# A change to a kernel

A Trainium2 kernel in Tile for eight cores. Each change is traced through the code before it is run; then its result is given, and at the end why.

## The inputs

From the reference program:

~~~python
D_MODEL = 1024
BATCH = 1
SEQ = 256
DEPTH = 2
GRID_W = 64
HEAD_DIM = 64
RMS_EPS = 1e-6
NEG_INF = -1e30
Q_BLOCK = 128
A_HEADS = 4
NA_ROWS_MAX = 8
NA_COLS = 16
B_HEADS = 4
DILATED_BRANCHES = ((128, 1), (512, 4), (2048, 16))
C_HEADS = 8
C_KV_HEADS = 2
ROPE_THETA = 10000.0
A_W = A_HEADS * HEAD_DIM
B_W = B_HEADS * HEAD_DIM
C_W = C_HEADS * HEAD_DIM
C_KV_W = C_KV_HEADS * HEAD_DIM
MIX_W = A_W + B_W + C_W
IN_SPLITS = (A_W, A_W, A_W, B_W, B_W, B_W, C_W, C_KV_W, C_KV_W)
IN_COLS = sum(IN_SPLITS)
N_GROUPS = 4
EXPERTS_PER_GROUP = 8
N_EXPERTS = N_GROUPS * EXPERTS_PER_GROUP
TOP_K_IN_GROUP = 2
D_EXPERT = 512
MOE_BLOCK = 256
kernel_name = "hybrid_na_dilated_gqa_hiermoe_encoder"
_drawn_inputs = setup_float32
def setup_float32(seed: int = 0) -> dict:
    key = jax.random.key(0)
    ks = jax.random.split(key, 16)
    f32 = jnp.float32
    nrm = jax.random.normal
    return {
        "x": nrm(ks[0], (BATCH, SEQ, D_MODEL), f32),
        "norm1_g": 1.0 + 0.05 * nrm(ks[1], (DEPTH, D_MODEL), f32),
        "w_in": nrm(ks[2], (DEPTH, D_MODEL, IN_COLS), f32) * D_MODEL ** -0.5,
        "qk_norm_g": 1.0 + 0.05 * nrm(ks[3], (DEPTH, 3, 2, HEAD_DIM), f32),
        "na_rpb": 0.1 * nrm(ks[4], (DEPTH, A_HEADS, 2 * NA_ROWS_MAX - 1, 2 * NA_COLS - 1), f32),
        "mix_norm_g": 1.0 + 0.05 * nrm(ks[5], (DEPTH, MIX_W), f32),
        "w_out": nrm(ks[6], (DEPTH, MIX_W, D_MODEL), f32) * MIX_W ** -0.5,
        "norm2_g": 1.0 + 0.05 * nrm(ks[7], (DEPTH, D_MODEL), f32),
        "w_router_group": nrm(ks[8], (DEPTH, D_MODEL, N_GROUPS), f32) * D_MODEL ** -0.5,
        "b_router_group": 0.01 * nrm(ks[9], (DEPTH, N_GROUPS), f32),
        "w_router_expert": nrm(ks[10], (DEPTH, D_MODEL, N_EXPERTS), f32) * D_MODEL ** -0.5,
        "b_router_expert": 0.01 * nrm(ks[11], (DEPTH, N_EXPERTS), f32),
        "w_gate": nrm(ks[12], (DEPTH, N_EXPERTS, D_MODEL, D_EXPERT), f32) * D_MODEL ** -0.5,
        "w_up": nrm(ks[13], (DEPTH, N_EXPERTS, D_MODEL, D_EXPERT), f32) * D_MODEL ** -0.5,
        "w_down": nrm(ks[14], (DEPTH, N_EXPERTS, D_EXPERT, D_MODEL), f32) * D_EXPERT ** -0.5,
    }
def setup_float32(seed=0):
    import zlib
    import numpy as np
    out = dict(_drawn_inputs(seed))
    spreads = {}
    factors = {'b_router_group': 5.938, 'b_router_expert': 3.823}
    for name, (base, spread) in spreads.items():
        noise = np.random.default_rng([zlib.crc32(name.encode()), seed]).standard_normal(out[name].shape)
        drawn = base * np.exp(spread * noise) if base else spread * noise
        out[name] = jnp.asarray(drawn.astype(out[name].dtype))
    for name, factor in factors.items():
        out[name] = (out[name] * factor).astype(out[name].dtype)
    return out
def setup_inputs():
    return {k: jnp.asarray(v).astype(jnp.bfloat16) for k, v in setup_float32(0).items()}
~~~

## The kernel

This version passes the check below. Parts that the changes do not touch are left out, as marked.

~~~python
import contextlib
import ml_dtypes
import numpy as np
import concourse.bass as bass
import concourse.tile as tile
from concourse import mybir
BF = mybir.dt.bfloat16
F32 = mybir.dt.float32
I32 = mybir.dt.int32
U32 = mybir.dt.uint32
ALU = mybir.AluOpType
ACT = mybir.ActivationFunctionType
X = mybir.AxisListType.X
XY = mybir.AxisListType.XY
ALLC = ("core_a", "core_b", "hbm")
ENG4 = (mybir.EngineType.PE, mybir.EngineType.Activation, mybir.EngineType.DVE, mybir.EngineType.Pool)
PUMP = ((12, 8, 35, 1), (2, 13, 7, 99))
W1 = (21, 0)
PAD = (14, 0)
GROUPS = [list(range(8))]
EPS = 1e-6
CAP = 96
def input_shard_spec():
    return {
        "x": (None, None, ALLC),
        "norm1_g": (None, ALLC),
        "norm2_g": (None, ALLC),
        "w_out": (None, None, ALLC),
        "w_router_group": (None, ALLC, None),
        "w_router_expert": (None, ALLC, None),
        "w_gate": (None, ALLC, None, None),
        "w_up": (None, ALLC, None, None),
        "w_down": (None, ALLC, None, None),
    }
def _pack(cols, dt):
    off, out, o = {}, [], 0
    for k, v in cols.items():
        off[k] = (o, v.shape[1])
        o += v.shape[1]
        out.append(np.broadcast_to(v, (128, v.shape[1])))
    return np.concatenate(out, 1).astype(dt), off
def _const_f32():
    p = np.arange(128)
    cols = {}
    n_freq = 16
    inv = 10000.0 ** (-np.arange(n_freq) / n_freq)
    cos = np.zeros((128, 2, 2, 2, 16))
    sin = np.zeros((128, 2, 2, 2, 16))
    for j in range(2):
        t = 128 * j + p
        for ax, pos in enumerate((t // 64, t % 64)):
            ang = pos[:, None].astype(np.float32) * inv[None].astype(np.float32)
            cos[:, j, ax, 0] = cos[:, j, ax, 1] = np.cos(ang)
            sin[:, j, ax, 0] = -np.sin(ang)
            sin[:, j, ax, 1] = np.sin(ang)
    cols["cos"] = cos.reshape(128, 128)
    cols["sin"] = sin.reshape(128, 128)
    return _pack(cols, np.float32)
def _const_bf():
    p = np.arange(128)
    cols = {}
    cols["ident"] = np.eye(128)
    cols["tri"] = (p[:, None] < p[None, :]).astype(np.float32)
    cols["ones"] = np.ones((128, 128))
    cols["iota"] = np.arange(288.0)[None]
    return _pack(cols, ml_dtypes.bfloat16)
def _core_tables():
# ... lines 68 to 70 left out
    for core in range(8):
        for j in range(2):
            q = 128 * j + p
            if core < 4:
# ... lines 75 to 78 left out
                b = np.where(ok, 0.0, -1e30)
            else:
                h = core - 4
                slope = 2.0 ** (-8.0 * (h + 1) / 4)
# ... lines 83 to 90 left out
    for core in range(4):
        for hh in range(2):
            for u in range(64):
                flip[core, 64 * hh + 63 - u, 64 * hh + u] = 1.0
    full = np.concatenate([tabs.reshape(8, 128, 1024), flip], 2).astype(ml_dtypes.bfloat16)
    iot = np.zeros((8, 128, 8), np.uint32)
# ... lines 97 to 100 left out
def kernel(tc, ins, outs):
# ... lines 102 to 110 left out
    with contextlib.ExitStack() as ctx:
        const = ctx.enter_context(tc.sbuf_pool(name="const", bufs=1))
        wexp = ctx.enter_context(tc.sbuf_pool(name="wexp", bufs=5))
        wattn = ctx.enter_context(tc.sbuf_pool(name="wattn", bufs=2))
        ex = ctx.enter_context(tc.sbuf_pool(name="ex", bufs=1))
        sb = ctx.enter_context(tc.sbuf_pool(name="sb", bufs=1))
        sm = ctx.enter_context(tc.sbuf_pool(name="sm", bufs=1))
        psm = ctx.enter_context(tc.psum_pool(name="psm", bufs=4))
        psg = ctx.enter_context(tc.psum_pool(name="psg", bufs=1))
        pst = ctx.enter_context(tc.psum_pool(name="pst", bufs=2))
        gub = [psg.tile([128, 512], F32, name=f"gub{i}") for i in range(2)]
        for g in gub:
            nc.vector.memset(g[:], 0.0)
        def mmt(shape, dt=F32, name="mmt"):
            return psm.tile(shape, dt, tag="mm", name=name)
        def tt(shape, dt=F32, name="tt"):
            return pst.tile(shape, dt, tag="t", name=name)
        cf = const.tile([128, cf_np.shape[1]], F32, name="cf")
        cb = const.tile([128, cb_np.shape[1]], BF, name="cb")
        def CF(k):
            o, n = cf_off[k]
            return cf[:, o:o + n]
        def CB(k):
            o, n = cb_off[k]
            return cb[:, o:o + n]
        ident = CB("ident")
        xin = const.tile([128, 2, 128], BF, name="xin")
# ... lines 138 to 140 left out
        gnb = const.tile([128, 4], BF, name="gnb")
# ... lines 142 to 146 left out
        def after(i, name):
            tc.add_manual_dep(i.ins, name, mybir.DependencyInfo(mybir.DependencyClass.Sync, mybir.DependencyReason.DATA), reason="pace")
        def small(out, in_):
            small_q.append((out, in_))
        last = [None]
        def flush(n=99):
            for o, i_ in small_q[:n]:
                last[0] = nc.sync.dma_start(out=o, in_=i_)
            del small_q[:n]
        def bulk(out, in_, pace=True):
            i = nc.sync.dma_start(out=out, in_=in_)
            if gate[0] is not None:
                after(i, gate[0])
                gate[0] = None
            if pace and len(bulk_q) >= depth[0]:
                after(i, bulk_q[-depth[0]].ins.name)
            bulk_q.append(i)
            flush(1)
        win_t, wout_t, gqk_t, rp_t, wr_t, rb_t, g2_t = [], [], [], [], [], [], []
        def load_win(l):
            win = wattn.tile([128, 8, 384], BF, name="win", bufs=1)
            win_t.append(win)
            w = ins["w_in"][l].rearrange("(k p) n -> p k n", p=128)
            ab = (pid // 4) * 768 + (pid % 4) * 64
            starts = [ab, pid * 64 + 1536, ab + 256, (pid // 4) * 64 + 2048, ab + 512, (pid // 4) * 64 + 2176]
            for i, s in enumerate(starts):
                bulk(win[:, :, 64 * i:64 * i + 64], w[:, :, bass.ds(s, 64)], pace=l > 0)
                yield
        def load_small(l):
            gq = wattn.tile([128, 4, 64], BF, name="gq")
# ... lines 177 to 180 left out
            rp = wattn.tile([128, 2, 256], BF, name="rp")
            for r in range(4):
                off = l * 1860 + (pid % 4) * 465 + ((7 - r) * 31 + 15 - 63)
                a = bass.AP(tensor=ins["na_rpb"], offset=off, ap=[[1, 64], [31, 4], [1, 64]])
                hh = r % 2
                small(rp[64 * hh:64 * hh + 64, r // 2, :].rearrange("p (a b) -> p a b", a=4), a)
            rp_t.append(rp)
        def load_small2(l):
            wrb = wattn.tile([128, 36], BF, name="wrb")
# ... lines 190 to 192 left out
            rbb = wattn.tile([128, 40], BF, name="rbb")
# ... lines 194 to 197 left out
            g2 = wattn.tile([128, 128], BF, name="g2")
            small(g2[:], ins["norm2_g"][l:l + 1, :].broadcast_to([128, 128]))
            g2_t.append(g2)
        def load_wout(l):
            wo = wattn.tile([128, 8, 128], BF, name="wo")
            wout_t.append(wo)
            for s in range(2):
                bulk(wo[64 * s:64 * s + 64, :, :], ins["w_out"][l, 512 * s:512 * s + 512, :].rearrange("(r d) n -> d r n", d=64))
                yield
        wts = [[[None] * 3 for _ in range(4)] for _ in range(2)]
        def load_w(l, e, kind, halves=False):
            name = ("wg", "wu", "wd")[kind]
            dst = wexp.tile([128, 4, 1024] if kind == 2 else [128, 8, 512], BF, name=name)
            wts[l][e][kind] = dst
            kk = dst.shape[1]
            v = ins[("w_gate", "w_up", "w_down")[kind]][l, e].rearrange("(k p) n -> p k n", p=128)
            for hh in range(4):
                ks, ns = slice(hh * kk // 4, (hh + 1) * kk // 4), slice(None)
                if halves:
                    ks, ns = slice(2 * (hh % 2), 2 * (hh % 2) + 2), slice(512 * (hh // 2), 512 * (hh // 2) + 512)
                bulk(dst[:, ks, ns], v[:, ks, ns])
                yield
        def stream():
            yield from load_wout(0)
            load_small2(0)
            for e in range(4):
                for kind in range(2):
                    yield from load_w(0, e, kind)
            for _ in zip(*[load_w(0, e, 2, True) for e in range(4)]):
                for _ in range(4):
                    yield
# ... lines 229 to 234 left out
            for e in range(1, 4):
                for kind in range(2):
                    yield from load_w(1, e, kind)
            for _ in zip(*[load_w(1, e, 2, True) for e in range(1, 4)]):
                for _ in range(3):
                    yield
        pieces = stream()
        def pump(n, ins_=None, d=5):
            depth[0] = d
            if ins_ is not None:
                gate[0] = ins_.ins.name
            for _ in range(n):
                if next(pieces, pieces) is pieces:
                    assert not small_q
                    break
        tab = const.tile([128, 1152], BF, name="tab")
        flip = tab[:, 1024:1152]
        iot = const.tile([128, 8], U32, name="iot")
        mg = const.tile([128, 2], BF, name="mg")
# ... lines 254 to 273 left out
        small(iot[:], iot_d[bass.ds(pid, 1)].rearrange("o p a -> (o p) a"))
        pump(PUMP[0][0])
        rel = const.tile([128, 1], F32, name="rel")
        blk = const.tile([128, 2], F32, name="blk")
# ... lines 278 to 280 left out
        nhalf = const.tile([128, 8], F32, name="nhalf")
        nc.vector.memset(nhalf[:], -0.5)
        gn = const.tile([128, 4], F32, name="gn")
        mgf = const.tile([128, 2], F32, name="mgf")
        hTall = ex.tile([128, 8, 256], BF, name="hTall")
        OTall = ex.tile([128, 8, 256], BF, name="OTall")
        h2all = ex.tile([128, 8, 256], BF, name="h2all")
        yrc = [ex.tile([128, 8, 128], BF, name=f"yrc{j}") for j in range(2)]
        lga = [ex.tile([128, 8, 82], F32, name="lga")] * 2
        s1a = [ex.tile([128, 9, 2], F32, name=f"s1a{l}") for l in range(2)]
        for l in range(2):
            nc.vector.memset(s1a[l][:, 8], EPS)
        s2a = [ex.tile([128, 8, 4], F32, name=f"s2a{l}") for l in range(2)]
# ... lines 294 to 297 left out
        AG = "R p f -> S p R f"
        x2 = sb.tile([128, 2, 128], F32, name="x2")
        neg1 = const.tile([128, 2], F32, name="neg1")
        nc.vector.memset(neg1[:], -1.0)
        eps2 = const.tile([128, 2, 2], F32, name="eps2")
        nc.vector.memset(eps2[:, :, 0], EPS / 4)
        nc.vector.memset(eps2[:, :, 1], EPS / 8)
        with tc.collective(replica_groups=GROUPS, shared_outs=[t[:] for t in shared] + [t[:, 0:8] for t in s1a] + hTj + OTj, sems=23) as cc, \
                tc.manual_schedule(engines={*ENG4, mybir.EngineType.SP}):
            sems = cc.sems
            def send(dst, src, sem):
                cc.remote_dma_broadcast_einops(dst, src, remote_sem=sem, repeat=AG)
            def recv(dst, sem):
                cc.wait_inc(sem, 16, acquire=[dst])
            def powm(r, v, shape):
                nh = nhalf[:, 0:int(np.prod(shape[1:]))]
                if len(shape) == 3:
                    nh = nh.rearrange("p (a b) -> p a b", a=shape[1])
                nc.gpsimd.tensor_tensor(r, v, nh, ALU.pow)
            def warm(n, early=False):
                src = xin[:].rearrange("p a b -> p (a b)") if early else cb[:, 0:384]
                for _ in range(n):
                    nc.tensor.matmul(gub[0][:, 0:src.shape[1]], lhsT=ident, rhs=src, start=True, stop=True)
            iw = sb.tile([128, 2, 136], BF, name="iw")
            identf = sb.tile([128, 128], F32, name="identf")
# ... lines 323 to 325 left out
            def gain_tables(l, engs):
                eng = engs[0]
                gq = gqk_t[l]
                gtab = sb.tile([128, 2, 4, 64], F32, name="gtab")
                gsin = sb.tile([128, 2, 2, 64], F32, name="gsin")
                gs = sb.tile([128, 4, 64], F32, name="gs")
                eng.tensor_scalar(gs[:, 0:2, :], gq[:, 0:2, :], 0.125, None, ALU.mult)
                eng.tensor_copy(gs[:, 2:4, :], gq[:, 2:4, :])
                gc = gs[:, 1:4:2, :]
                gv = gc.rearrange("p q (a s f) -> p q a s f", a=2, s=2)
                for j in range(2):
                    eng = engs[j]
                    eng.tensor_copy(gtab[:, j, 0:4:2, :], gs[:, 0:4:2, :])
                    eng.tensor_tensor(gtab[:, j, 1:4:2, :], gc,
                                            CF("cos")[:, 64 * j:64 * j + 64].unsqueeze(1).broadcast_to([128, 2, 64]), ALU.mult)
                    sv = CF("sin")[:, 64 * j:64 * j + 64].rearrange("p (a s f) -> p a s f", a=2, s=2)
                    ov = gsin[:, j].rearrange("p q (a s f) -> p q a s f", a=2, s=2)
                    for s in range(2):
                        eng.tensor_tensor(ov[:, :, :, s, :], gv[:, :, :, 1 - s, :],
                                                sv[:, :, s, :].unsqueeze(1).broadcast_to([128, 2, 2, 16]), ALU.mult)
                tabs.append((gtab, gsin))
            x1T = None
            for l in range(2):
                S = sems[10 * l:10 * l + 10]
                xgT = sb.tile([128, 256], BF, name="xgT")
                ss1 = sm.tile([128, 2], F32, name="ss1")
                if l == 0:
# ... lines 353 to 357 left out
                    for j in range(2):
                        js = slice(128 * j, 128 * j + 128)
                        nc.vector.tensor_scalar(xgT[:, js], pxf[:, js], gn[:, 0:1], None, ALU.mult)
                        send(hTj[j], xgT[:, js], S[8 * j])
                    nc.gpsimd.tensor_copy(x2[:], xin[:])
                else:
                    for j in range(2):
                        recv(yrc[j][:], Sp[6 + j])
                        js = slice(128 * j, 128 * j + 128)
                        if j == 0:
                            pxs = sm.tile([128, 128], F32, name="pxs", tag="junk")
                            nc.vector.tensor_reduce(pxs[:], yrc[0][:].rearrange("p r t -> p t r"), X, ALU.add)
                        else:
                            pxs = mmt([128, 128], name="px")
                            for R in range(8):
                                nc.tensor.matmul(pxs[:], lhsT=ident, rhs=yrc[1][:, R, :], start=(R == 0), stop=(R == 7))
                        i = nc.vector.scalar_tensor_tensor(xgT[:, js], pxs[:], gn[:, 1:2], x1gT[:, js], ALU.mult, ALU.add)
                        send(hTj[j], xgT[:, js], S[8 * j])
                    pump(PUMP[1][0], i, 2)
                    x2 = sb.tile([128, 2, 128], F32, name="x2")
                    for j in range(2):
# ... lines 379 to 382 left out
                for j in range(2):
                    jk1 = sm.tile([128, 128], F32, name="jk1", tag="junk")
                    nc.scalar.activation(jk1[:], (x2 if l else xin)[:, j], ACT.Square, scale=1.0 / 32, accum_out=ss1[:, j:j + 1])
                send(s1a[l][:, 0:8], ss1[:], S[1])
                if l:
                    pump(PUMP[1][1], nc.gpsimd.memset(rel[:], 0.0))
                warm(W1[l], l == 0)
                pps, sqs = [], []
                for j in range(2):
                    recv(hTj[j], S[8 * j])
                    pp = mmt([128, 256], name="proj")
                    for R in range(8):
                        nc.tensor.matmul(pp[:], lhsT=hTj[j][:, R, :], rhs=win_t[l][:, R, 0:256],
# ... lines 396 to 398 left out
                for j in range(2):
                    for R in range(8):
                        nc.tensor.matmul(pv_[:, j], lhsT=hTj[j][:, R, :], rhs=win_t[l][:, R, 256:384],
                                         start=(R == 0), stop=(R == 7))
                sca = [mmt([128, 256], name=f"scA{j}") for j in range(2)]
                for j in range(2):
                    nc.tensor.matmul(sca[j][:], lhsT=ident, rhs=tab[:, 256 * j:256 * j + 256], start=True, stop=False)
# ... lines 406 to 409 left out
                v1 = sm.tile([128, 2], F32, name="v1")
                ev1 = sm.tile([128, 2], F32, name="ev1")
                i = nc.vector.tensor_reduce(v1[:], s1a[l][:].rearrange("p r j -> p j r"), X, ALU.add)
                nc.vector.tensor_scalar(ev1[:], v1[:], EPS, None, ALU.mult)
                r1 = sm.tile([128, 2], F32, name="r1")
                powm(r1[:], v1[:], [128, 2])
# ... lines 416 to 418 left out
                qkT = sb.tile([128, 2, 2, 128], BF, name="qkT")
                V = sb.tile([128, 2, 128], BF, name="V")
                r4s, uns = [], []
                def norm_a(j):
                    sq = sm.tile([128, 4, 64], F32, name="sqp", tag="s1k", bufs=4)
                    nc.scalar.activation(sq[:].rearrange("p a b -> p (a b)"), pps[j][:, 0:256], ACT.Square)
                    ss4 = sm.tile([128, 4], F32, name="ss4", bufs=2)
                    nc.vector.tensor_reduce(ss4[:], sq[:], X, ALU.add)
                    r4 = sm.tile([128, 4], F32, name="r4", bufs=2)
                    r4v = sm.tile([128, 4], F32, name="r4v", bufs=2)
                    nc.vector.tensor_scalar(r4v[:], ss4[:], 1.0 / 64, ev1[:, j:j + 1], ALU.mult, ALU.add)
                    powm(r4[:], r4v[:], [128, 4])
                    r4s.append(r4)
                def rope(j):
                    un = sm.tile([128, 4, 64], F32, name="un", tag="s1k", bufs=4)
                    ppv = pps[j][:, 0:256].rearrange("p (i d) -> p i d", i=4)
                    nc.vector.tensor_tensor(un[:], ppv, gtab[:, j], ALU.mult)
                    cs = sm.tile([128, 2, 64], F32, name="cs", bufs=2)
                    pv = ppv[:, 1:4:2, :].rearrange("p q (a s f) -> p q a s f", a=2, s=2)
                    csv = cs[:].rearrange("p q (a s f) -> p q a s f", a=2, s=2)
                    gsv = gsin[:, j].rearrange("p q (a s f) -> p q a s f", a=2, s=2)
                    for s in range(2):
                        nc.vector.tensor_tensor(csv[:, :, :, s, :], pv[:, :, :, 1 - s, :], gsv[:, :, :, s, :], ALU.mult)
                    uns.append((un, cs))
                def rope_add(j):
                    un, cs = uns[j]
                    nc.vector.tensor_tensor(un[:, 1:4:2, :], un[:, 1:4:2, :], cs[:], ALU.add)
                def norm_b(j):
                    qk = sm.tile([128, 4, 64], BF, name="qk", bufs=2)
                    nc.vector.tensor_tensor(qk[:], uns[j][0][:], r4s[j][:].unsqueeze(2).broadcast_to([128, 4, 64]), ALU.mult)
                    pq = tt([128, 2, 128], BF, name="pq")
                    for i in range(2):
                        nc.tensor.transpose(pq[:, i, :], qk[:].rearrange("p a b -> p (a b)")[:, 128 * i:128 * i + 128], ident)
                    return pq
# ... lines 453 to 458 left out
                for j in range(2):
                    nc.scalar.activation(V[:, j, :], pv_[:, j], ACT.Copy, scale=r1[:, j:j + 1])
                pq = norm_b(0)
                nc.scalar.copy(qkT[:, :, 0, :], pq[:])
# ... lines 463 to 467 left out
                warm(2)
                scc = [mmt([128, 256], name=f"scC{j}") for j in range(2)]
                sc = [sca[0][:], sca[1][:], scc[0][:], scc[1][:]]
                for s in range(2):
# ... lines 472 to 475 left out
                nm = sm.tile([128, 4], F32, name="nm")
                lsum = sm.tile([128, 4], F32, name="lsum")
                rl = sm.tile([128, 4], F32, name="rl")
                PP = sb.tile([128, 2048], BF, name="PP", tag="A4")
                P = PP[:, 0:1024].rearrange("p (a b) -> p a b", a=4)
                PT = PP[:, 1024:2048].rearrange("p (a b c) -> p a b c", a=4, b=2)
# ... lines 482 to 487 left out
                OT = sb.tile([128, 256], BF, name="OT")
                sqo = sb.tile([128, 256], F32, name="sq1")
                ptps, ops = [], []
                for j in range(2):
                    ptp = tt([128, 2, 2, 128], BF, name="ptp")
                    for s in range(2):
                        i = 2 * s + j
                        if i:
                            nc.vector.reciprocal(rl[:, i:i + 1], lsum[:, i:i + 1])
                        nc.vector.tensor_scalar(P[:, i, :], P[:, i, :], rl[:, i:i + 1], None, ALU.mult)
                        for jk in range(2):
                            nc.tensor.transpose(ptp[:, s, jk, :], P[:, i, 128 * jk:128 * jk + 128], ident)
# ... lines 500 to 502 left out
                for j in range(2):
                    op = mmt([128, 128], name=f"op{j}")
                    for s in range(2):
                        for jk in range(2):
# ... lines 507 to 511 left out
                for j in range(2):
                    nc.scalar.activation(OT[:, 128 * j:128 * j + 128], ops[j][:], ACT.Copy, scale=mgf[:, l:l + 1])
                    send(OTj[j], OT[:, 128 * j:128 * j + 128], S[2 + 7 * j])
                for j in range(2):
# ... lines 516 to 520 left out
                sso = sm.tile([128, 4], F32, name="sso")
                i = nc.vector.tensor_tensor(sso[:].rearrange("p (a b) -> p a b", a=2), pso[:], eps2[:], ALU.add)
                send(s2a[l][:], sso[:], S[3])
                pump(PUMP[l][l + 1], i)
                if l == 0:
                    nc.gpsimd.tensor_copy(gn[:, 2:4], gnb[:, 2:4])
                wrg = sm.tile([128, 40], F32, name="wrg")
                nc.gpsimd.memset(wrg[:], 0.0)
                nc.gpsimd.tensor_scalar(wrg[:, 0:4], wr_t[l][:, 0:4], gn[:, 2 + l:3 + l], None, ALU.mult)
                nc.gpsimd.tensor_scalar(wrg[:, 8:40], wr_t[l][:, 4:36], gn[:, 2 + l:3 + l], None, ALU.mult)
                warm(8)
                accab = mmt([128, 2, 2, 128], name="accab")
                accc = mmt([128, 2, 128], name="accc")
                for j in range(2):
                    recv(OTj[j], S[2 + 7 * j])
# ... lines 536 to 542 left out
                gv_ = sm.tile([128, 2, 3], F32, name="gv")
# ... lines 544 to 547 left out
                rg = sm.tile([128, 2, 3], F32, name="rg")
                for j in range(2):
                    powm(rg[:, j], gv_[:, j], [128, 3])
                x1 = sb.tile([128, 2, 128], F32, name="x1")
                ta = sm.tile([128, 2, 128], F32, name="ta", tag="s1k", bufs=4)
                tb = sm.tile([128, 2, 128], F32, name="tb", tag="s1k", bufs=4)
                tcc = sm.tile([128, 2, 128], F32, name="tcc", tag="s1k", bufs=4)
                h2u = sb.tile([128, 2, 128], BF, name="h2u")
                lgp = sm.tile([128, 2, 41], F32, name="lgp")
                junk = sm.tile([128, 128], F32, name="junk")
                px1 = tt([128, 256], name="px1")
                x1T = sb.tile([128, 256], F32, name="x1T")
                for j in range(2):
                    nc.scalar.activation(tcc[:, j], accc[:, j], ACT.Copy, scale=rg[:, j, 2:3])
                def x1_a(j):
                    nc.vector.scalar_tensor_tensor(ta[:, j], accab[:, j, 0], rg[:, j, 0:1], x2[:, j], ALU.mult, ALU.add)
                def x1_b(j):
                    nc.vector.scalar_tensor_tensor(tb[:, j], accab[:, j, 1], rg[:, j, 1:2], ta[:, j], ALU.mult, ALU.add)
                def x1_c(j):
                    nc.vector.tensor_tensor(x1[:, j], tcc[:, j], tb[:, j], ALU.add)
# ... lines 568 to 572 left out
                x1_c(1)
                nc.vector.tensor_tensor(h2u[:], x1[:], g2_t[l][:].unsqueeze(1).broadcast_to([128, 2, 128]), ALU.mult)
                pl = tt([128, 2, 40], name="pl")
                for j in range(2):
                    nc.tensor.transpose(px1[:, 128 * j:128 * j + 128], x1[:, j], identf[:])
                    nc.scalar.copy(x1T[:, 128 * j:128 * j + 128], px1[:, 128 * j:128 * j + 128])
                    nc.scalar.activation(junk[:], x1[:, j], ACT.Square, scale=1.0 / 32, accum_out=lgp[:, j, 40:41])
                for j in range(2):
                    nc.tensor.matmul(pl[:, j, :], lhsT=x1T[:, 128 * j:128 * j + 128], rhs=wrg[:], start=True, stop=True)
# ... lines 582 to 588 left out
                v2 = sm.tile([128, 2], F32, name="v2")
                i = nc.vector.tensor_reduce(v2[:], lgv[:, :, 40, :], X, ALU.add)
                pump(PUMP[l][l + 2], i, 5)
                r2 = sm.tile([128, 2], F32, name="r2")
                powm(r2[:], v2[:], [128, 2])
                lgs = sm.tile([128, 2, 40], F32, name="lgs")
                nc.vector.tensor_reduce(lgs[:], lgv[:, :, 0:40, :], X, ALU.add)
                recv(h2all[:], S[4])
                h2nt = sb.tile([128, 2048], BF, name="h2n", tag="A4")
                h2n = h2nt[:].rearrange("p (j r c) -> p j r c", j=2, r=8)
                for j in range(2):
                    nc.scalar.activation(h2n[:, j], h2all[:, :, 128 * j:128 * j + 128], ACT.Copy, scale=r2[:, j:j + 1])
                lg = sm.tile([128, 2, 40], F32, name="lg")
                for j in range(2):
                    nc.vector.scalar_tensor_tensor(lg[:, j], lgs[:, j], r2[:, j:j + 1], rb_t[l][:], ALU.mult, ALU.add)
                g8v = sm.tile([128, 2, 8], F32, name="g8v")
                g8i = sm.tile([128, 2, 8], U32, name="g8i")
# ... lines 606 to 609 left out
                pen = sm.tile([128, 2, 4], F32, name="pen")
                nc.vector.tensor_tensor(pen[:], iot[:, 4:8].unsqueeze(1).broadcast_to([128, 2, 4]),
                                        g8i[:, :, 0:1].broadcast_to([128, 2, 4]), ALU.not_equal)
                em = sm.tile([128, 2, 4, 8], F32, name="em")
                nc.vector.scalar_tensor_tensor(em[:], pen[:].unsqueeze(3).broadcast_to([128, 2, 4, 8]), -1e30,
                                               lg[:, :, 8:40].rearrange("p j (a b) -> p j a b", a=4), ALU.mult, ALU.add)
                emf = em[:].rearrange("p j a b -> p j (a b)")
                e8v = sm.tile([128, 2, 8], F32, name="e8v")
                e8i = sm.tile([128, 2, 8], U32, name="e8i")
# ... lines 619 to 622 left out
                eq = sm.tile([128, 2, 2, 4], F32, name="eq")
                nc.vector.tensor_tensor(eq[:], iot[:, 0:4].unsqueeze(1).unsqueeze(1).broadcast_to([128, 2, 2, 4]),
                                        e8i[:, :, 0:2].unsqueeze(3).broadcast_to([128, 2, 2, 4]), ALU.is_equal)
                M = sm.tile([128, 2, 4], BF, name="M")
                nc.vector.tensor_tensor(M[:], eq[:, :, 0], eq[:, :, 1], ALU.add)
                Mn = sm.tile([128, 2, 4], BF, name="Mn")
                nc.vector.tensor_scalar(Mn[:], M[:], 1.0, 1024.0, ALU.subtract, ALU.mult)
                pr = tt([128, 3, 4], name="pr")
                for j in range(2):
# ... lines 632 to 638 left out
                rk = sb.tile([128, 3, 4], F32, name="rk")
                nc.vector.tensor_copy(rk[:], pr[:])
                cnt = sb.tile([128, 8], I32, name="cnt")
                def onehot(dst, es, o, w):
                    n = len(range(4)[es])
                    nc.vector.tensor_tensor(dst, CB("iota")[:, o:o + w].unsqueeze(1).unsqueeze(1).broadcast_to([128, 2, n, w]),
                                            rk[:, 0:2, es].unsqueeze(3).broadcast_to([128, 2, n, w]), ALU.is_equal)
                O1 = sb.tile([128, 2, 4 * CAP], BF, name="O1")
                O1m = O1[:, :, 0:256].rearrange("p j (e c) -> p j e c", e=4)
                O1o = O1[:, :, 256:384].rearrange("p j (e c) -> p j e c", e=4)
                onehot(O1m[:, :, 0:2, :], slice(0, 2), 0, 64)
                nc.vector.tensor_reduce(cnt[:, 4:5], rk[:, 2, :], X, ALU.max)
                onehot(O1o[:], slice(0, 4), 64, 32)
                nc.vector.tensor_scalar(cnt[:, 5:6], cnt[:, 4:5], 64, CAP, ALU.max, ALU.min)
                onehot(O1m[:, :, 2:4, :], slice(2, 4), 0, 64)
                ngm = sm.tile([128, 2], F32, name="ngm")
                nc.gpsimd.tensor_scalar(ngm[:], g8v[:, :, 0], -1.0, None, ALU.mult)
                dl = sm.tile([128, 2], F32, name="dl")
                nc.gpsimd.tensor_tensor(dl[:], e8v[:, :, 1], e8v[:, :, 0], ALU.subtract)
                gex = sm.tile([128, 2, 4], F32, name="gex")
                gsum = sm.tile([128, 2], F32, name="gsum")
                for j in range(2):
                    nc.scalar.activation(gex[:, j], lg[:, j, 0:4], ACT.Exp, bias=ngm[:, j:j + 1], accum_out=gsum[:, j:j + 1])
                ed = sm.tile([128, 2], F32, name="ed")
                nc.scalar.activation(ed[:], dl[:], ACT.Exp)
                den = sm.tile([128, 2], F32, name="den")
                nc.gpsimd.tensor_scalar(den[:], ed[:], 2.0, 2.0, ALU.mult, ALU.add)
                nc.gpsimd.tensor_tensor(den[:], den[:], gsum[:], ALU.mult)
                ww = sm.tile([128, 2, 2], F32, name="ww")
                nc.gpsimd.tensor_tensor(ww[:, :, 0], den[:], neg1[:], ALU.pow)
                nc.gpsimd.tensor_tensor(ww[:, :, 1], ww[:, :, 0], ed[:], ALU.mult)
                wq = sm.tile([128, 2, 2, 4], F32, name="wq")
                nc.gpsimd.tensor_tensor(wq[:], eq[:], ww[:].unsqueeze(3).broadcast_to([128, 2, 2, 4]), ALU.mult)
                W = sb.tile([128, 2, 4], F32, name="W")
                nc.gpsimd.tensor_tensor(W[:], wq[:, :, 0], wq[:, :, 1], ALU.add)
                Whl = iw[:, :, 128:136].rearrange("p j (e h) -> p j e h", e=4)
                nc.gpsimd.tensor_copy(Whl[:, :, :, 0], W[:])
                nc.gpsimd.tensor_tensor(Whl[:, :, :, 1], W[:], Whl[:, :, :, 0], ALU.subtract)
                nc.gpsimd.tensor_copy(cnt[:, 0:4], rk[:, 2, :])
                if l == 0:
                    x1gT = sb.tile([128, 256], F32, name="x1gT", tag="sq1")
                    nc.gpsimd.tensor_scalar(x1gT[:], x1T[:], gn[:, 1:2], None, ALU.mult)
                def gather(pgx, ov, h):
                    for R in range(4 * h, 4 * h + 4):
                        for j in range(2):
                            nc.tensor.matmul(pgx[:, R - 4 * h, :], lhsT=h2n[:, j, R, :], rhs=ov(j),
                                             start=(j == 0), stop=(j == 1))
                def gate_up(e, xg, w, hb):
                    wg, wu, _ = wts[l][e]
                    hh = sm.tile([128, 4, w], BF, name=f"hh{w}", bufs=hb)
                    for half_ in range(2):
                        gu = gub[half_][:, 0:4 * CAP].rearrange("p (a b c) -> p a b c", a=2, b=2)
                        for gi, wt in enumerate((wg, wu)):
                            for f2 in range(2):
                                ft = 2 * half_ + f2
                                for k in range(8):
                                    lw = wt[:, k, 128 * ft:128 * ft + 128]
                                    if w == CAP:
                                        nc.tensor.matmul(gu[:, gi, f2, :].shape_from_register(shp), lhsT=lw,
                                                         rhs=xg[:, k, :].shape_from_register(shp), start=(k == 0), stop=(k == 7))
                                    else:
                                        nc.tensor.matmul(gu[:, gi, f2, 0:w], lhsT=lw, rhs=xg[:, k, :], start=(k == 0), stop=(k == 7))
                        th = sm.tile([128, 2, CAP], F32, name="th", bufs=2)
                        nc.scalar.activation(th[:, :, 0:w], gu[:, 0, :, 0:w], ACT.Tanh, scale=0.5)
                        sg = sm.tile([128, 2, CAP], F32, name="sg", bufs=2)
                        nc.vector.scalar_tensor_tensor(sg[:, :, 0:w], th[:, :, 0:w], 1.0, gu[:, 0, :, 0:w], ALU.add, ALU.mult)
                        nc.vector.tensor_tensor(hh[:, 2 * half_:2 * half_ + 2, :], sg[:, :, 0:w], gu[:, 1, :, 0:w], ALU.mult)
                    return hh
                def down(e, hh, ws):
                    wd = wts[l][e][2]
                    py = tt([128, 512], name="py")
                    for ft in range(4):
                        for n in range(2):
                            nc.tensor.matmul(py[64 * n:64 * n + 64, :], lhsT=hh[:, ft, 0:64], rhs=wd[:, ft, 512 * n:512 * n + 512],
                                             start=(ft == 0), stop=(ft == 3), skip_group_check=True)
                    yb = sm.tile([128, 512], BF, name="yb", tag="ybq", bufs=6)
                    nc.scalar.activation(yb[:], py[:], ACT.Copy, scale=ws)
                    return yb
                xga = sb.tile([128, 32 * CAP], BF, name="xga", tag="B6")
                xgv = xga[:].rearrange("p (e r c) -> p e r c", e=4, r=8)
                xgs = [xgv[:, e] for e in range(4)]
                def gather_s(o, es, cs):
                    for h in range(2):
                        pgx = mmt([128, 4, 128], name="pgx")
                        gather(pgx, lambda j: O1[:, j, o:o + 128], h)
                        src = pgx[:].rearrange("p r (e c) -> p e r c", c=cs.stop - cs.start)
                        dst = xgv[:, es, 4 * h:4 * h + 4, cs]
                        if h == 0:
                            nc.vector.tensor_copy(dst, src)
                        else:
                            nc.scalar.copy(dst, src)
                gather_s(0, slice(0, 2), slice(0, 64))
                n_max = nc.tensor.value_load(cnt[0:1, 5:6], min_val=64, max_val=CAP)
                shp = nc.tensor.shape_register(l)
                mv = nc.tensor.move_shape([shp], [[(1, n_max)]])
                gather_s(256, slice(0, 4), slice(64, CAP))
                gather_s(128, slice(2, 4), slice(0, 64))
                Sc = sb.tile([128, 3, 2, 128], BF, name="Sc")
                Ws = sb.tile([128, 3], F32, name="Ws")
                def slots(q):
                    psx = mmt([128, 2, 136], name="psx")
                    for j in range(2):
                        nc.tensor.matmul(psx[:, j, :], lhsT=O1[:, j, 128 * q:128 * q + 128], rhs=iw[:, j, :], start=True, stop=True)
                    nc.scalar.copy(Sc[:, q], psx[:, :, 0:128])
                    w, e0 = (64, 2 * q) if q < 2 else (32, 0)
                    for i in range(128 // w):
                        nc.vector.tensor_reduce(Ws[w * i:w * i + w, q:q + 1], psx[w * i:w * i + w, :, 128 + 2 * (e0 + i):130 + 2 * (e0 + i)], XY, ALU.add)
                hhs = [gate_up(0, xgs[0], CAP, 4)]
                slots(0)
                hhs.append(gate_up(1, xgs[1], CAP, 4))
                slots(1)
                def down_mm(q, n, py, fts):
                    w, e0, o = (64, 2 * q, 0) if q < 2 else (32, 0, 64)
                    for ft in fts:
                        for i in range(128 // w):
                            nc.tensor.matmul(py[w * i:w * i + w, :], lhsT=hhs[e0 + i][:, ft, o:o + w],
                                             rhs=wts[l][e0 + i][2][:, ft, 512 * n:512 * n + 512],
                                             start=(ft == 0), stop=(ft == 3), skip_group_check=True)
                def down_ev(q, n, py):
                    yb = sm.tile([128, 512], BF, name="ybq", bufs=6)
                    if n == 0:
                        nc.scalar.activation(yb[:], py[:], ACT.Copy, scale=Ws[:, q:q + 1])
                    else:
                        nc.vector.tensor_scalar(yb[:], py[:], Ws[:, q:q + 1], None, ALU.mult)
                    return yb
                def down_q(q, n, py):
                    down_mm(q, n, py, range(4))
                    return down_ev(q, n, py)
                def scat(q, n, yb, start, stop, js=(0, 1)):
                    if l == 0:
                        for b in range(4):
                            nc.tensor.matmul(ys[2 * n + b // 2][:, 256 * (b % 2):256 * (b % 2) + 256], lhsT=yb[:, 128 * b:128 * b + 128],
                                             rhs=Sc[:, q].rearrange("p j t -> p (j t)"), start=start and b % 2 == 0, stop=stop,
                                             skip_group_check=True)
                        return
                    for j in js:
                        nc.tensor.matmul(ys[2 * j + n][:], lhsT=Sc[:, q, j, :], rhs=yb[:], start=start, stop=stop)
                hhs.append(gate_up(2, xgs[2], CAP, 4))
                slots(2)
                hhs.append(gate_up(3, xgs[3], CAP, 4))
                if l == 0:
                    yq = {}
                    ys = [mmt([128, 512], name=f"ys{i}") for i in range(4)]
                    for n in range(2):
                        pys = [tt([128, 512], name="py"), tt([128, 512], name="py"), gub[n]]
                        for fh in range(2):
                            for q in range(3):
# ... lines 786 to 788 left out
                        for q in range(3):
                            yb = sm.tile([128, 512], BF, name="ybq", bufs=6)
                            if q != 1:
                                nc.scalar.activation(yb[:], pys[q][:], ACT.Copy, scale=Ws[:, q:q + 1])
                            else:
                                nc.vector.tensor_scalar(yb[:], pys[q][:], Ws[:, q:q + 1], None, ALU.mult)
                            yq[q, n] = yb
                    for q in range(3):
                        scat(q, 1, yq[q, 1], q == 0, q == 2)
                else:
                    ys = [mmt([128, 512], name=f"ys{i}") for i in range(4)]
                    yq = {}
                    for n in range(2):
                        for q in range(3):
                            py = tt([128, 512], name="py") if q < 2 else gub[n]
                            down_mm(q, n, py, range(4))
                            yb = sm.tile([128, 512], BF, name="ybq", bufs=6)
                            if q != 1:
                                nc.scalar.activation(yb[:], py[:], ACT.Copy, scale=Ws[:, q:q + 1])
                            else:
                                nc.vector.tensor_scalar(yb[:], py[:], Ws[:, q:q + 1], None, ALU.mult)
                            yq[q, n] = yb
                            if n and q == 0:
# ... lines 812 to 817 left out
                def extra(e, b):
                    Ox = sm.tile([128, 2, 1, 64], BF, name="Ox")
                    onehot(Ox[:], slice(e, e + 1), CAP + 64 * b, 64)
                    xg = sm.tile([128, 8, 64], BF, name="xgx", tag="s1k", bufs=4)
                    for h in range(2):
                        pgx = tt([128, 4, 64], name="pgxx")
                        gather(pgx, lambda j: Ox[:, j, 0, :], h)
                        nc.vector.tensor_copy(xg[:, 4 * h:4 * h + 4, :], pgx[:])
                    hh = gate_up(e, xg, 64, 1)
                    psx = tt([128, 2, 128], BF, name="psxx")
                    Scx = sm.tile([128, 2, 128], BF, name="Scx")
# ... lines 829 to 837 left out
                    Wx = sm.tile([128, 1], F32, name="Wx")
                    nc.vector.tensor_reduce(Wx[:], psw[:], X, ALU.add)
                    yb = down(e, hh, Wx[:])
                    if l == 0:
                        for b in range(8):
# ... lines 843 to 851 left out
                mx = nc.values_load(cnt[0:1, 4:5], engines=ENG4, min_val=0, max_val=256)
                with tc.If(mx > CAP, preferred_fallthrough_block=False):
                    warm(PAD[l])
                    for e in range(4):
                        ce = nc.values_load(cnt[0:1, e:e + 1], engines=ENG4, min_val=0, max_val=256)
                        with tc.If(ce > CAP, preferred_fallthrough_block=False):
                            extra(e, 0)
                            with tc.If(ce > CAP + 64, preferred_fallthrough_block=False):
                                extra(e, 1)
                                extra(e, 2)
                yTt = sb.tile([128, 32 * CAP], BF, name="yT", tag="B6")
                yT = yTt[:, 0:2048].rearrange("p (j s c) -> p j s c", s=8, j=2)
                for j in range(2):
                    if l == 0:
                        for i in range(4):
                            src = ys[i][:].rearrange("p (s t) -> p s t", s=2)[:, :, 128 * j:128 * j + 128]
                            if i < 2:
                                nc.vector.tensor_copy(yT[:, j, 2 * i:2 * i + 2, :], src)
                            else:
                                nc.scalar.copy(yT[:, j, 2 * i:2 * i + 2, :], src)
                    else:
                        nc.vector.tensor_copy(yT[:, j, 0:4, :], ys[2 * j][:].rearrange("p (s c) -> p s c", s=4))
                        nc.scalar.copy(yT[:, j, 4:8, :], ys[2 * j + 1][:].rearrange("p (s c) -> p s c", s=4))
# ... lines 875 to 877 left out
                if l == 0:
                    pump(PUMP[0][3], nc.gpsimd.memset(rel[:], 0.0))
                    gain_tables(1, (nc.gpsimd, nc.gpsimd))
                else:
                    ob = sb.tile([128, 2, 128], BF, name="ob")
                    recv(yrc[0][:], S[6])
                    po = sm.tile([128, 128], F32, name="po", tag="junk")
# ... lines 885 to 887 left out
                    pA = sm.tile([128, 2, 128], F32, name="pA", tag="s1k", bufs=4)
                    pB = sm.tile([128, 128], F32, name="pB", tag="s1k", bufs=4)
# ... lines 890 to 892 left out
                    po = sm.tile([128, 128], F32, name="po", tag="junk")
# ... lines 894 to 901 left out
                    for h in range(2):
                        hs = slice(64 * h, 64 * h + 64)
                        recv(oall[1][hs], sems[21 + h])
                        eng = nc.scalar if h == 0 else nc.sync
                        eng.dma_start(out=out[0, 128 + 64 * h:192 + 64 * h, :].rearrange("p (r c) -> p r c", r=8), in_=oall[1][hs])
~~~

## The check

Each version is built for the chip and then run in the instruction-level simulator with its race detector on. The run must end, and the outputs must be finite and agree with the reference within bounds. A version can fail by a data race, a semaphore race, a deadlock, NaN or inf, wrong values, a read of memory that it has not written, or a refusal by the build. The simulator fills memory that was never written with NaN and refuses most reads of bytes that still belong to an earlier tile. Tile gives a tile its slot at its first write; tiles of one tag take their slots in the order in which the code first writes them, while other ready work may be reordered; a deadlock over slots is found when the kernel is built.

## Change 1, to the kernel above

~~~diff
--- before.py
+++ after.py
@@ -14,7 +14,7 @@
 XY = mybir.AxisListType.XY
 ALLC = ("core_a", "core_b", "hbm")
 ENG4 = (mybir.EngineType.PE, mybir.EngineType.Activation, mybir.EngineType.DVE, mybir.EngineType.Pool)
-PUMP = ((12, 8, 35, 1), (2, 13, 7, 99))
+PUMP = ((11, 8, 36, 1), (2, 13, 7, 99))
 W1 = (21, 0)
 PAD = (14, 0)
 GROUPS = [list(range(8))]
@@ -686,23 +686,21 @@
                 def gate_up(e, xg, w, hb):
                     wg, wu, _ = wts[l][e]
                     hh = sm.tile([128, 4, w], BF, name=f"hh{w}", bufs=hb)
-                    for half_ in range(2):
-                        gu = gub[half_][:, 0:4 * CAP].rearrange("p (a b c) -> p a b c", a=2, b=2)
-                        for gi, wt in enumerate((wg, wu)):
-                            for f2 in range(2):
-                                ft = 2 * half_ + f2
-                                for k in range(8):
-                                    lw = wt[:, k, 128 * ft:128 * ft + 128]
-                                    if w == CAP:
-                                        nc.tensor.matmul(gu[:, gi, f2, :].shape_from_register(shp), lhsT=lw,
-                                                         rhs=xg[:, k, :].shape_from_register(shp), start=(k == 0), stop=(k == 7))
-                                    else:
-                                        nc.tensor.matmul(gu[:, gi, f2, 0:w], lhsT=lw, rhs=xg[:, k, :], start=(k == 0), stop=(k == 7))
-                        th = sm.tile([128, 2, CAP], F32, name="th", bufs=2)
-                        nc.scalar.activation(th[:, :, 0:w], gu[:, 0, :, 0:w], ACT.Tanh, scale=0.5)
-                        sg = sm.tile([128, 2, CAP], F32, name="sg", bufs=2)
-                        nc.vector.scalar_tensor_tensor(sg[:, :, 0:w], th[:, :, 0:w], 1.0, gu[:, 0, :, 0:w], ALU.add, ALU.mult)
-                        nc.vector.tensor_tensor(hh[:, 2 * half_:2 * half_ + 2, :], sg[:, :, 0:w], gu[:, 1, :, 0:w], ALU.mult)
+                    gus = [gub[gi][:, 0:4 * CAP].rearrange("p (b c) -> p b c", b=4) for gi in range(2)]
+                    for gu, wt in zip(gus, (wg, wu)):
+                        for ft in range(4):
+                            for k in range(8):
+                                lw = wt[:, k, 128 * ft:128 * ft + 128]
+                                if w == CAP:
+                                    nc.tensor.matmul(gu[:, ft, :].shape_from_register(shp), lhsT=lw,
+                                                     rhs=xg[:, k, :].shape_from_register(shp), start=(k == 0), stop=(k == 7))
+                                else:
+                                    nc.tensor.matmul(gu[:, ft, 0:w], lhsT=lw, rhs=xg[:, k, :], start=(k == 0), stop=(k == 7))
+                    th = sm.tile([128, 4, CAP], F32, name="th", bufs=1)
+                    nc.scalar.activation(th[:, :, 0:w], gus[0][:, :, 0:w], ACT.Tanh, scale=0.5)
+                    sg = sm.tile([128, 4, CAP], F32, name="sg", bufs=1)
+                    nc.vector.scalar_tensor_tensor(sg[:, :, 0:w], th[:, :, 0:w], 1.0, gus[0][:, :, 0:w], ALU.add, ALU.mult)
+                    nc.vector.tensor_tensor(hh[:], sg[:, :, 0:w], gus[1][:, :, 0:w], ALU.mult)
                     return hh
                 def down(e, hh, ws):
                     wd = wts[l][e][2]
~~~

### Trace

1. The diff in order.
 - `PUMP` row 0 goes from `(12, 8, 35, 1)` to `(11, 8, 36, 1)`. It touches the split of `bulk` and `small` DMAs over the pump calls of layer 0.
 - `gate_up`: the loop over `half_` goes. `gus` becomes two views of `gub[0]` and `gub[1]`, each `[128, 4, 96]`: gate in bank 0, up in bank 1.
 - The matmul loops run weight, then `ft`, then `k`. The register-shaped operands are now `gu[:, ft, :]`.
 - `th` and `sg` go from `[128, 2, CAP]`, `bufs=2`, to `[128, 4, CAP]`, `bufs=1`. There is one tanh, one `scalar_tensor_tensor` and one multiply into `hh[:]` instead of two of each.

2. `PUMP` totals. Cumulative counts at the four pumps of layer 0 were 12, 20, 55, 56 and are now 11, 19, 55, 56. From the third pump on, the same pieces have been issued, so every later pump, with the layer 1 weights among them, starts at the same piece. What differs is that piece 12 moves to the second pump and piece 20 to the third.

3. Which pieces move? `load_wout(0)` yields 2, after which `load_small2(0)` queues its small loads. Pieces 3 to 6 are `wg` of expert 0, 7 to 10 its `wu`, and 11 to 14 `wg` of expert 1. Piece 15 starts `wu` of expert 1, and 19 starts `wg` of expert 2. So piece 12 is the second quarter of expert 1's `wg` and piece 20 the second quarter of expert 2's. Gate and up weights are read first in `gate_up`, written after the third pump; pieces 3 to 34 are all issued by 55, and the 16 down pieces end at 50. Each weight is written before it is read. `wout_t[0]` is filled by pieces 1 and 2.

4. Does a small load now come after its reader? Each `bulk` calls `flush(1)`, so the first pump sends at most one small load fewer. `iot` is the last small load queued before that pump, on a first-in list, and is read only after the third pump, where the counts agree again. The loads of `load_small2` enter after piece 2; `wr_t` and `g2_t` are read after the second pump, by which 19 flushes have run. Whether a load queued before `iot` was the twelfth in line and is read between the first two pumps depends on lines 254 to 273, which are left out together with parts of `load_small` and `load_small2`. Nothing printed shows such a load, so this stays a small residue.

5. Gates and pace of the moved pieces. `gate[0]` goes to the first bulk of a pump: piece 12 instead of 13 waits for the `sso` instruction, and piece 20 instead of 21 for the `v2` reduction. Could either instruction need that piece? `sso` comes from the attention output, and `v2` from `s2a` statistics and the router; neither reads expert weights. Pacing waits on the bulk five earlier, which sits earlier on the same SP queue. No cycle forms.

6. Views and bounds in `gate_up`. `gub[gi][:, 0:384]` is 1536 bytes of a 2048-byte bank; `(b c)` with `b=4` gives `c=96`. Trip `ft=0` covers columns 0 to 95, `ft=2` 192 to 287, `ft=3` 288 to 383. The old operand `gu[:, gi, f2, :]` was also `[128, 96]` with unit step, so `move_shape([shp], [[(1, n_max)]])` still describes the free dimension of both output and `xg[:, k, :]`.

7. Accumulation flags. The Trainium skill's PSUM page states that a `first_mm` matmul clears the written bits of the whole bank over its quadrants, so two groups open in one bank and quadrant that both use `first_mm` would break. Trip `ft=0` runs k 0 to 7 with `start` at 0 and `stop` at 7, and only then does `ft=1` start. At k=0 of `ft=1` the bits of columns 0 to 95 are cleared, but their data stay and no later matmul adds to them. The last trip, `ft=3`, is the same. The groups stay sequential in both banks.

8. Columns past `n_max`. With `n_max` = 64, the views' columns 64 to 95 in each block are not written by the matmuls, yet tanh and both VectorE operations read all 96. Who wrote them? `nc.vector.memset(g[:], 0.0)` filled all 512 columns of both tiles. Later content is `warm` output (identity times finite constants, or `xin`), earlier expert results, or the `gub[n]` down product: all finite. Garbage slots in `hh` therefore stay finite. Slots at or past a count have all-zero one-hot columns in `O1`, hence zero `Ws` and zero `Sc` rows. Old gate and up values meet in different pairs than before, but finite times zero is still zero. No NaN source appears.

9. Values. `zip(gus, (wg, wu))` puts gate into `gus[0]` and up into `gus[1]`. `th = tanh(g/2)`, `sg = (th + 1) * g`, `hh = sg * up`; block `ft` of `hh` uses weight columns 128·ft onward, as `down_mm` expects with `hhs[...][:, ft, ...]`. The factor of 2 is absorbed where it was, by `den` holding `2 + 2*ed`.

10. Operand legality and shapes. The `scalar_tensor_tensor` has `th` in SBUF and `gus[0]` in PSUM; the multiply has `sg` in SBUF and `gus[1]` in PSUM. That is one PSUM tensor per VectorE instruction, which the skill's PSUM page requires. With `w=64`, the slices are `[128, 4, 64]` and `hh[:]` is `[128, 4, 64]`; with 96, `[128, 4, 96]`.

11. Bank conflicts. While PE fills `gub[1]` with up, ScalarE runs tanh on `gub[0]` and VectorE reads `gub[0]` after `th` is ready: different banks. ScalarE and VectorE on `gub[0]` are ordered by `th`. For expert 1, the gate matmuls overwrite `gub[0]`, which must follow expert 0's tanh and `sg`; the up matmuls follow the final multiply. All are accesses to the same tiles, for which Tile places the waits. The later `pys` use of `gub[n]` is ordered likewise.

12. Slots with `bufs=1`. Expert 1's `th` needs expert 0's `th` released, whose last reader is `sg` of expert 0, earlier on VectorE. Expert 1's `sg` needs expert 0's multiply, also earlier on the same queue. For `gub`, PE for expert 1 waits for expert 0's tanh, `sg` and multiply, and these wait for expert 0's matmuls. No cycle. Each tag keeps 1536 bytes per partition: two times 768 before, one times 1536 now. `extra` calls `gate_up` with width 64 one call after another, and `th` and `sg` are dead at each return, so one slot is enough inside the `If` blocks too. Part of `extra` is left out, but the call and its `hh` are printed.

13. Weighing. The riskiest new access is the single wide read of `gus[0]` and `gus[1]` including columns past `n_max`; the full `memset` of `gub` and the zero one-hot columns close it. The remaining doubt is the unseen small-load queue at the first pump. The forecast is a pass.

Verdict before the run: it passes the check (chance of passing: 88 in 100).

### Result

The version passed the check.

## Why change 1 passed

A near version read memory that it had not written, or went out of bounds:

~~~text
concourse.bass_interp.WorkerFailure: Worker process crashed during simulation: 1 (exit code 1), 2 (exit code 1), 3 (exit code 1), 4 (exit code 1), 5 (exit code 1), 6 (exit code 1), 7 (exit code 1), 8 (exit code 1)
Worker 1 raised RuntimeError: Attempt to read data for psum tensor gu_795 (id: 29) accessed memory that's potentially conflicting with
- pgx_752 (line 125, id: 25)
(The other workers' errors are in this exception's `raised`, and on stderr.)
~~~

From that version to this one:

~~~diff
--- before.py
+++ after.py
@@ -687,22 +687,19 @@
                     wg, wu, _ = wts[l][e]
                     hh = sm.tile([128, 4, w], BF, name=f"hh{w}", bufs=hb)
-                    for half_ in range(2):
-                        gt = mmt([128, 512], name="gu") if w == CAP else gub[half_]
-                        gu = gt[:, 0:4 * CAP].rearrange("p (a b c) -> p a b c", a=2, b=2)
-                        for gi, wt in enumerate((wg, wu)):
-                            for f2 in range(2):
-                                ft = 2 * half_ + f2
-                                for k in range(8):
-                                    lw = wt[:, k, 128 * ft:128 * ft + 128]
-                                    if w == CAP:
-                                        nc.tensor.matmul(gu[:, gi, f2, :].shape_from_register(shp), lhsT=lw,
-                                                         rhs=xg[:, k, :].shape_from_register(shp), start=(k == 0), stop=(k == 7))
-                                    else:
-                                        nc.tensor.matmul(gu[:, gi, f2, 0:w], lhsT=lw, rhs=xg[:, k, :], start=(k == 0), stop=(k == 7))
-                        th = sm.tile([128, 2, CAP], F32, name="th", bufs=2)
-                        nc.scalar.activation(th[:, :, 0:w], gu[:, 0, :, 0:w], ACT.Tanh, scale=0.5)
-                        sg = sm.tile([128, 2, CAP], F32, name="sg", bufs=2)
-                        nc.vector.scalar_tensor_tensor(sg[:, :, 0:w], th[:, :, 0:w], 1.0, gu[:, 0, :, 0:w], ALU.add, ALU.mult)
-                        nc.vector.tensor_tensor(hh[:, 2 * half_:2 * half_ + 2, :], sg[:, :, 0:w], gu[:, 1, :, 0:w], ALU.mult)
+                    gus = [gub[gi][:, 0:4 * CAP].rearrange("p (b c) -> p b c", b=4) for gi in range(2)]
+                    for gu, wt in zip(gus, (wg, wu)):
+                        for ft in range(4):
+                            for k in range(8):
+                                lw = wt[:, k, 128 * ft:128 * ft + 128]
+                                if w == CAP:
+                                    nc.tensor.matmul(gu[:, ft, :].shape_from_register(shp), lhsT=lw,
+                                                     rhs=xg[:, k, :].shape_from_register(shp), start=(k == 0), stop=(k == 7))
+                                else:
+                                    nc.tensor.matmul(gu[:, ft, 0:w], lhsT=lw, rhs=xg[:, k, :], start=(k == 0), stop=(k == 7))
+                    th = sm.tile([128, 4, CAP], F32, name="th", bufs=1)
+                    nc.scalar.activation(th[:, :, 0:w], gus[0][:, :, 0:w], ACT.Tanh, scale=0.5)
+                    sg = sm.tile([128, 4, CAP], F32, name="sg", bufs=1)
+                    nc.vector.scalar_tensor_tensor(sg[:, :, 0:w], th[:, :, 0:w], 1.0, gus[0][:, :, 0:w], ALU.add, ALU.mult)
+                    nc.vector.tensor_tensor(hh[:], sg[:, :, 0:w], gus[1][:, :, 0:w], ALU.mult)
                     return hh
                 def down(e, hh, ws):
~~~

The riskiest point is that each expert's matmuls write only the first `n_max` columns (64 to 96) of a block, through `shape_from_register(shp)`, while `ACT.Tanh` and the two VectorE operations read all 96 when `w == CAP`. The columns past `n_max` need bytes of the same tile.

In this version `gus` are views of `gub[0]` and `gub[1]`. These have a private pool, `psg`, and are filled once by `nc.vector.memset(g[:], 0.0)`; later writers leave finite values. Unused slots have zero columns in `O1`, hence zero `Sc` rows and zero `Ws`, so finite leftovers add nothing.

The near version took `gt = mmt([128, 512], name="gu") if w == CAP`, a fresh tile of the tag `mm`, whose slots earlier held `pgx`. Nothing filled it beyond `n_max`, so the wide read met bytes still belonging to `pgx`. The message names `gu_795` and `pgx_752`; the reader is likely the tanh, which it does not name.

The deciding rule is the check's: most reads of bytes that still belong to an earlier tile are refused, and the wide read is one of them. The regrouping itself keeps the `ft` groups in sequence within a bank, as the Trainium skill's PSUM page needs, and each VectorE instruction reads one PSUM tensor.

On a chip. No chip run of this version is shown, and a pass in the simulator leaves that open.

The trace in hindsight. The forecast was right. Step 8 decided it: it asked who wrote the columns past `n_max`, and closed with the `memset` of all 512 columns and the zero one-hot columns. Step 13 named that read as the riskiest access, and the near version's message bears this out. Step 4 rested on left-out lines, the small loads queued before `iot`; the pass settles that doubt in the simulator. Step 12 leaned in part on the printed call inside `extra`, part of which is left out.

To carry over. Where a matmul's width comes from a register but its readers use the full width, check that the tile was filled in full under its own name, above all if it comes from a rotating tag whose slots hold another tile's bytes.
